# A change to a kernel

A Trainium2 kernel in Tile for eight cores. Each change is traced through the code before it is run; then its result is given, and at the end why.

## The inputs

From the reference program:

~~~python
D_MODEL = 1024
BATCH = 1
SEQ = 1024
DEPTH = 2
CHUNK = 64
N_MIXERS = 2
N_MLSTM = (DEPTH + 1) // 2
N_DIFF = DEPTH // 2
M_HEADS = 4
M_DK = D_MODEL // M_HEADS
M_DV = D_MODEL // M_HEADS
M_CONV = 4
M_IN_COLS = 2 * M_HEADS * M_DK + 2 * M_HEADS * M_DV + 2 * M_HEADS
D_HEADS = 8
D_HD = D_MODEL // (2 * D_HEADS)
D_VD = 2 * D_HD
D_IN_COLS = 3 * D_HEADS * D_VD
Q_BLOCK = 128
REL_BUCKETS = 32
REL_MAX_DIST = 128
D_FF = 2816
FFN_CONV = 3
LN_EPS = 1e-5
DEEPNORM_ALPHA = (2.0 * DEPTH) ** 0.25
DEEPNORM_BETA = (8.0 * DEPTH) ** -0.25
kernel_name = "hybrid_mlstm_diffattn_convffn_trunk"
_drawn_inputs = setup_float32
def setup_float32(seed: int = 0) -> dict:
    key = jax.random.key(0)
    ks = jax.random.split(key, 24)
    f32 = jnp.float32
    nrm = lambda k, shape, s: jax.random.normal(k, shape, f32) * s
    D = D_MODEL
    b_i = nrm(ks[7], (N_MLSTM, M_HEADS), 0.1)
    b_f = jnp.linspace(3.0, 6.0, M_HEADS, dtype=f32)[None, :] + nrm(ks[8], (N_MLSTM, M_HEADS), 0.1)
    return {
        "x": nrm(ks[0], (BATCH, SEQ, D), 1.0),
        "c": nrm(ks[1], (BATCH, D), 1.0),
        "w_ada": nrm(ks[2], (DEPTH, D, 6 * D), 0.1 * D ** -0.5),
        "b_ada": nrm(ks[3], (DEPTH, 6 * D), 0.02),
        "ln_g": 1.0 + nrm(ks[4], (DEPTH, 2, D), 0.02),
        "ln_b": nrm(ks[5], (DEPTH, 2, D), 0.02),
        "m_w_in": nrm(ks[6], (N_MLSTM, D, M_IN_COLS), D ** -0.5),
        "m_b_gate": jnp.concatenate([b_i, b_f], axis=-1),
        "m_conv_w": nrm(ks[9], (N_MLSTM, M_CONV, 2 * M_HEADS * M_DK), M_CONV ** -0.5),
        "m_conv_b": nrm(ks[10], (N_MLSTM, 2 * M_HEADS * M_DK), 0.02),
        "m_norm_g": 1.0 + nrm(ks[11], (N_MLSTM, M_HEADS * M_DV), 0.02),
        "m_w_out": nrm(ks[12], (N_MLSTM, M_HEADS * M_DV, D), DEEPNORM_BETA * (M_HEADS * M_DV) ** -0.5),
        "d_w_in": nrm(ks[13], (N_DIFF, D, D_IN_COLS), D ** -0.5),
        "d_lambda": nrm(ks[14], (N_DIFF, 4, D_HD), 0.1),
        "d_norm_g": 1.0 + nrm(ks[15], (N_DIFF, D_HEADS * D_VD), 0.02),
        "d_w_out": nrm(ks[16], (N_DIFF, D_HEADS * D_VD, D), DEEPNORM_BETA * (D_HEADS * D_VD) ** -0.5),
        "rel_bias": nrm(ks[17], (REL_BUCKETS, D_HEADS), 0.3),
        "f_w_up": nrm(ks[18], (DEPTH, D, 2 * D_FF), D ** -0.5),
        "f_conv_w": nrm(ks[19], (DEPTH, FFN_CONV, 2 * D_FF), FFN_CONV ** -0.5),
        "f_conv_b": nrm(ks[20], (DEPTH, 2 * D_FF), 0.02),
        "f_w_down": nrm(ks[21], (DEPTH, D_FF, D), DEEPNORM_BETA * D_FF ** -0.5),
    }
def setup_float32(seed=0):
    import zlib
    import numpy as np
    out = dict(_drawn_inputs(seed))
    spreads = {}
    factors = {'m_conv_b': 8.0, 'm_norm_g': 8.0, 'd_norm_g': 8.0, 'f_conv_b': 5.935}
    for name, (base, spread) in spreads.items():
        noise = np.random.default_rng([zlib.crc32(name.encode()), seed]).standard_normal(out[name].shape)
        drawn = base * np.exp(spread * noise) if base else spread * noise
        out[name] = __import__('jax').numpy.asarray(drawn.astype(out[name].dtype))
    for name, factor in factors.items():
        out[name] = (out[name] * factor).astype(out[name].dtype)
    return out
def setup_inputs():
    return {k: jnp.asarray(v).astype(jnp.bfloat16) for k, v in setup_float32(0).items()}
~~~

## The kernel

This version passes the check below. Parts that the changes do not touch are left out, as marked.

~~~python
import math
from contextlib import ExitStack
import numpy as np
import concourse.bass as bass
# ... lines 5 to 10 stand in the diff
ALPHA = 4.0 ** 0.25
LINIT = 0.8 - 0.6 * math.exp(-0.3)
EPS = 1e-5
NEG = -1e30
G8 = [list(range(8))]
# ... lines 16 to 35 left out
    oh[15] -= 1.0
    return oh
def _trineg():
    tri = np.where(np.arange(128)[:, None] > np.arange(128)[None, :], NEG, 0.0)
# ... lines 40 to 50 stand in the diff
            pass
def kernel(tc, ins, outs):
    nc = tc.nc
    out = outs[0]
    SP, PE, DVE, SC, PL = nc.sync, nc.tensor, nc.vector, nc.scalar, nc.gpsimd
    pid = nc.partition_id()
    head = pid // 2
    half = pid % 2
    rpar = (pid // 2) % 2
    order = {mybir.EngineType.PE, mybir.EngineType.Pool, mybir.EngineType.SP}
    with ExitStack() as es:
        cst = es.enter_context(tc.tile_pool(name="cst", bufs=1))
        wk = es.enter_context(tc.tile_pool(name="wk", bufs=2))
        rg = es.enter_context(tc.tile_pool(name="rg", bufs=1))
        pp = es.enter_context(tc.tile_pool(name="pp", bufs=1, space=bass.MemoryType.PSUM))
# ... lines 66 to 76 stand in the diff
            return rg.tile(shape, dt, name=name, offset=off)
        oh_d = nc.inline_tensor(_onehots(), name="relonehot")
        id_d = nc.inline_tensor(np.eye(128, dtype=np.float32), name="ident")
        pm = np.zeros((128, 128), np.float32)
# ... lines 81 to 87 left out
        sel_d = nc.inline_tensor(sel, name="parity")
        idb = cst.tile([128, 128], BF, name="idb")
        idf = cst.tile([128, 128], F32, name="idf")
        pmean = cst.tile([128, 128], F32, name="pmean")
        mk = cst.tile([128, 2, 128], F32, name="mk")
        self_ = cst.tile([1, 2, 128], F32, name="self")
        selb = cst.tile([1, 2, 128], BF, name="selb")
# ... lines 95 to 99 left out
        xt = [at(2048 * tb, [128, D], BF, f"x{tb}") for tb in range(8)]
        cT = cst.tile([128, 8], BF, name="cT")
        bA = cst.tile([128, 2], BF, name="bA")
        w0 = ins["m_w_in"][0]
        def wcols(start, n):
            return w0[:, bass.ds(start, n)].rearrange("(k p) n -> p k n", p=128)
        SP.dma_start(out=cT[:], in_=ins["c"][0, :].rearrange("(k p) -> p k", p=128))
# ... lines 107 to 112 stand in the diff
        wkT = at(63488, [128, 8, 256], BF, "wk")
        wv = at(67584, [128, 8, 258], BF, "wv")
        wo = at(71712, [128, 8, 256], BF, "wo")
        SP.dma_start(out=wv[:, :, 0:256], in_=wcols(2048 + head * 256, 256))
        for g in range(2):
            SP.dma_start(out=wv[:, :, 256 + g:257 + g], in_=wcols(4096 + 4 * g + head, 1))
        bg = cst.tile([128, 2, 1], BF, name="bg")
        SP.dma_start(out=bg[:], in_=ins["m_b_gate"][0].rearrange("(g h) -> g h", h=4)[:, bass.ds(head, 1)].partition_broadcast(128))
        SP.dma_start(out=wkT[:], in_=wcols(1024 + head * 256, 256))
        DVE.memset(pM[:], 0.0)
        SP.dma_start(out=pM[0:8, :], in_=ins["m_conv_w"][0].rearrange("j (s f) -> j s f", s=2)[:, :, bass.ds(head * 256, 256)])
        SP.dma_start(out=pM[8:10, :], in_=ins["m_conv_b"][0].rearrange("(s f) -> s f", s=2)[:, bass.ds(head * 256, 256)])
# ... lines 125 to 131 stand in the diff
        SP.dma_start(out=wo[:], in_=wcols(3072 + head * 256, 256))
        SP.dma_start(out=pA[0:4, :], in_=ins["b_ada"][0, bass.ds(pid * 512 + 2048, 512)].rearrange("(k p) -> k p", p=128))
        SP.dma_start(out=pA[4:10, :], in_=ins["b_ada"][1, bass.ds(pid * 768, 768)].rearrange("(k p) -> k p", p=128))
        SP.dma_start(out=pC[0:32, :], in_=ins["ln_g"].rearrange("l j (k p) -> (l j k) p", p=128))
        SP.dma_start(out=pC[32:64, :], in_=ins["ln_b"].rearrange("l j (k p) -> (l j k) p", p=128))
        wa2 = at(20480, [128, 8, 512], BF, "wa2")
        wa3 = at(28672, [128, 8, 768], BF, "wa3")
        SP.dma_start(out=wa2[:], in_=ins["w_ada"][0][:, bass.ds(pid * 512 + 2048, 512)].rearrange("(k p) n -> p k n", p=128))
        SP.dma_start(out=wa3[:], in_=ins["w_ada"][1][:, bass.ds(pid * 768, 768)].rearrange("(k p) n -> p k n", p=128))
        SP.dma_start(out=pmean[:], in_=pm_d[:])
        SP.dma_start(out=pF[0:12, :], in_=ins["f_conv_w"].rearrange("l j (s f) -> (l j) s f", s=2)[:, :, bass.ds(pid * 352, 352)])
        SP.dma_start(out=pF[12:16, :], in_=ins["f_conv_b"].rearrange("l (s f) -> (l s) f", s=2)[:, bass.ds(pid * 352, 352)])
        xres = []
        for X in range(2):
# ... lines 146 to 161 left out
        def load_wdn(l):
            wdn[l] = at(0, [128, 8, 3, D], BF, f"wdn{l}")
            for R in range(8):
# ... lines 165 to 167 left out
                ):
                    d = SP.dma_start(out=dst, in_=src)
                    tc.add_manual_dep(d.ins, last[0].name, mybir.DependencyInfo(mybir.DependencyClass.Sync, mybir.DependencyReason.DATA), reason="paced load")
                yield
        def load_ln(l, j):
            r = []
            for nm in ("ln_g", "ln_b"):
                t = cst.tile([128, 512], BF, name=nm, tag=nm, bufs=2)
                for hf in range(2):
                    SP.dma_start(out=t[hf * 64:hf * 64 + 64, :], in_=ins[nm][l, j, hf * 512:hf * 512 + 512].partition_broadcast(64))
                r.append(t)
            return r
        load_wout(0)
        load_wup(0)
        lnp0 = load_ln(0, 0)
# ... lines 183 to 190 stand in the diff
        PL.memset(one[:], 1.0)
        epsc = cst.tile([128, 2], F32, name="epsc")
        PL.memset(epsc[:], 0.0)
        PL.memset(epsc[:, 1:2], EPS)
        uT0 = at(75808, [128, 8, 1027], BF, "uT0")
        PL.memset(uT0[:, :, 0:3], 0.0)
# ... lines 197 to 199 left out
        def open_coll(outs_, n):
            state["g"] = tc.collective(replica_groups=G8, shared_outs=[t[:] for t in outs_], sems=n)
            state["cc"] = state["g"].__enter__()
            state["sems"] = list(state["cc"].sems)
        def close_coll():
            state["g"].__exit__(None, None, None)
        def send(dst, src, **pat):
            sm = state["sems"].pop(0)
            n = state["cc"].remote_dma_broadcast_einops(dst, src, remote_sem=sm, **pat)
            state["cc"].wait_inc(sm, n, acquire=[dst])
# ... lines 210 to 228 left out
        def xT(X):
            for k in range(8):
                p = mm(512, BF)
                for tb in range(4):
                    PE.transpose(p[:, tb * 128:tb * 128 + 128], xt[4 * X + tb][:, k * 128:k * 128 + 128], idb[:])
                o = uT0[:, k, 3 + X * 512:515 + X * 512]
                if k % 2:
                    SC.activation(o, p[:], ACT.Identity, bias=adaA[:, k:k + 1], scale=s0[:, k:k + 1])
                else:
                    DVE.tensor_scalar(o, p[:], s0[:, k:k + 1], adaA[:, k:k + 1], OP.mult, OP.add)
                yield
            for i in range(2):
                DVE.tensor_copy(uq[X][:, :, i, :], uT0[:, :, bass.ds(half * 128 + (X * 512 + i * 256), 131)])
# ... lines 242 to 260 left out
        def ada_rest():
# ... lines 262 to 276 left out
            coef = []
# ... lines 278 to 284 left out
            gates = []
            for i, g in enumerate((aL0[:, 0:8], aL0[:, 24:32], aL1[:, 16:24], aL1[:, 40:48])):
# ... lines 287 to 289 left out
                DVE.tensor_tensor(lo[:], g, hi[:], OP.subtract)
                gates.append((hi, lo))
            return coef, gates
        def gate_tile(hi, lo):
            p = mm()
            for k in range(8):
                o = p[(k // 4) * 64:(k // 4) * 64 + 64, (k % 4) * 128:(k % 4) * 128 + 128]
                for i, v in enumerate((hi, lo)):
                    PE.matmul(o, lhsT=v[:, k:k + 1].to_broadcast([128, 64]), rhs=idb[:], start=i == 0, stop=i == 1, skip_group_check=True)
# ... lines 299 to 304 stand in the diff
                    try:
                        next(g)
                    except StopIteration:
                        return
                yield
        def layer_norm(*a, **kw):
            return urgent(layer_norm_(*a, **kw))
        def layer_norm_(ybox, X, G1, lnp, coef, dst, final=False):
# ... lines 313 to 316 left out
            st = wk.tile([128, 6], F32, name="st", tag="st")
            DVE.bn_stats(st[:], z[:])
            mv = wk.tile([128, 2], F32, name="mv", tag="mv")
            DVE.bn_aggr(mv[:], st[:])
            DVE.scalar_tensor_tensor(mv[:, 1:2], mv[:, 0:1], mv[:, 0:1], mv[:, 1:2], OP.mult, OP.add)
            yield
            p = smt([128, 2])
            PE.matmul(p[:], lhsT=pmean[:], rhs=epsc[:], start=True, stop=False)
            PE.matmul(p[:], lhsT=pmean[:], rhs=mv[:], start=False, stop=True)
# ... lines 326 to 333 stand in the diff
                DVE.tensor_scalar(xh[:], z[:], ms[:, 0:1], ms[:, 3:4], OP.subtract, OP.mult)
                yield
                p = tpt()
                for c in range(4):
                    PE.transpose(p[:, c], xh[:, c * 128:(c + 1) * 128], idb[:])
                uo = wk.tile([128, 8, 64], BF, name="uo", tag="uo")
                cS, cB = coef
# ... lines 341 to 349 left out
            if final:
                DVE.tensor_tensor(xh[:], zf[:], lnp[1][:], OP.add)
                send(dst[:], xh[:], repeat="R p f -> S p R f")
            else:
                nx = cst.tile([128, 512], F32, name=f"xr{X}", tag=f"xr{X}")
                DVE.tensor_tensor(nx[:], zf[:], lnp[1][:], OP.add)
                xres[X] = nx
            yield
        def out_proj(l, X, lhs, ybox):
            y = mm()
# ... lines 360 to 366 stand in the diff
        for l in range(2):
            PL.memset(fhal[l][:], 0.0)
        def ffn_up(l, X, ug, hid):
            for b, (f0, n) in enumerate(FB):
                ys = []
                for s in range(2):
                    p = mm()
                    for k in range(8):
                        last[0] = PE.matmul(p[0:n, :], lhsT=wup[l][:, k, s * 352 + f0:s * 352 + f0 + n], rhs=ug[X][:, :, k, :], start=k == 0, stop=k == 7).ins
# ... lines 376 to 386 left out
                    if s == 1:
                        ge = f512()
                        SC.activation(ge[0:n, :], ys[1][0:n, :], ACT.Gelu)
                        act = wk.tile([128, 512], BF, name="act", tag="act", bufs=3)
                        DVE.tensor_tensor(act[0:n, :], ge[0:n, :], ys[0][0:n, :], OP.mult)
                        send(hid[X][b][:], act[0:n, :], rearrange="R p (S t) -> S p R t")
                    yield
        def ffn_down(l, X, hid, ybox):
            y = mm()
            for b, (_, n) in enumerate(FB):
# ... lines 397 to 403 stand in the diff
        qT = at(104736, [128, 2, 512], BF, "qT")
        V = at(106784, [128, 8, 257], BF, "V")
        P0 = [at(110912, [128, 4, 256], BF, "P0a"), at(112960, [128, 8, 256], BF, "P0b")]
        tho = [at(117056 + 1024 * X, [128, 2, 256], BF, f"tho{X}") for X in range(2)]
        nMb = [at(119104 + 1024 * X, [128, 256], F32, f"nMb{X}") for X in range(2)]
        nMd = [at(121152 + 2048 * X, [128, 2, 2, 128], F32, f"nMd{X}") for X in range(2)]
        rnM = at(125248, [1, 512], BF, "rnM")
        num = [at(126272 + 2080 * X, [128, 2, 257], F32, f"num{X}") for X in range(2)]
        rB = at(53248, [1, 512], F32, "rB")
        ra = at(55296, [1, 512], F32, "ra")
        rM = at(57344, [1, 512], F32, "rM")
        rfl = at(51200, [1, 512], F32, "rfl")
# ... lines 416 to 418 left out
        acol = cst.tile([128, 8], F32, name="acol")
        flo = [cst.tile([128, 2], F32, name=f"flo{X}") for X in range(2)]
# ... lines 421 to 427 left out
        def proj0(X):
# ... lines 429 to 438 left out
            with tc.high_priority():
                f = gt[:, :, 1]
                sm = wk.tile([128, 8], F32, name="smg", tag="smg")
# ... lines 442 to 461 left out
            def qblk(b):
                p = mm(262)
                for k in range(8):
                    last[0] = PE.matmul(p[:], lhsT=wqT[:, k, b * 128:b * 128 + 128], rhs=uq[X][:, k, :, :].rearrange("p i t -> p (i t)"), start=k == 0, stop=k == 7).ins
                w = [mpar(2 * j, b) for j in range(4)]
                xs = wk.tile([128, 2, 131], BF, name="qxs", tag="qxs")
                p3 = p[:].rearrange("p (i t) -> p i t", t=131)
                SC.copy(xs[:], p3)
                y = f512((128, 2, 128))
                SC.activation(y[:], p3[:, :, 3:131], ACT.Identity, bias=mpar(8, b), scale=w[3])
# ... lines 472 to 481 stand in the diff
                DVE.tensor_tensor_scan(rB[:], ones, row[0][:], carry[0], OP.mult, OP.add)
                DVE.tensor_tensor(ra[:], row[1][:], rB[:], OP.subtract)
                DVE.tensor_tensor_scan(rM[:], ones, ra[:], carry[1], OP.mult, OP.max)
                if X == 0:
                    DVE.tensor_copy(cr[:, 0:1], rB[:, 511:512])
                    DVE.tensor_copy(cr[:, 1:2], rM[:, 511:512])
# ... lines 488 to 519 stand in the diff
                p = mm(256)
# ... lines 521 to 526 stand in the diff
            for m in range(2 * X + 2):
                i0 = 1 if m == 2 * X + 1 else 0
                w = 256 - 128 * i0
                p = mm().rearrange("p (s n) -> p s n", s=2)
                W = wk.tile([128, 2, 256], BF, name="W", tag="W")
                for s in range(2):
                    sb = 2 * m + s
                    for b in range(2):
                        last[0] = PE.matmul(p[:, s, 0:w], lhsT=kT[:, b, sb * 128:sb * 128 + 128], rhs=qT[:, b, X * 256 + 256 - w:X * 256 + 256], start=b == 0, stop=b == 1).ins
                    a = acol[:, sb:sb + 1]
                    if m < 2 * X:
                        SC.activation(W[:, s, :], nMb[X][:], ACT.Exp, bias=a)
                    elif i0 == 0:
                        SC.activation(W[:, s, 0:128], nMd[X][:, 0, s], ACT.Exp, bias=a)
                        SC.activation(W[:, s, 128:256], nMb[X][:, 128:256], ACT.Exp, bias=a)
                    else:
                        SC.activation(W[:, s, 0:128], nMd[X][:, 1, s], ACT.Exp, bias=a)
                DVE.tensor_tensor(P0[X][:, 2 * m:2 * m + 2, 256 - w:256], p[:, :, 0:w], W[:, :, 0:w], OP.mult)
                yield
        def av0(X, hrecv):
            ssq = wk.tile([128, 4], F32, name="ssq", tag="ssq")
            for i in range(2):
                p = mm(257)
                n = 4 * X + 2 * i + 2
                for s in range(n):
                    last[0] = PE.matmul(p[:], lhsT=P0[X][:, s, i * 128:i * 128 + 128], rhs=V[:, s, :], start=s == 0, stop=s == n - 1).ins
                DVE.tensor_copy(num[X][:, i], p[:])
                jk = wk.tile([128, 256], BF, name="jk", tag="jk", bufs=1)
                SC.activation(jk[:], p[:, 0:256], ACT.Square, accum_out=ssq[:, i:i + 1])
                yield
            den = num[X][:, :, 256]
# ... lines 558 to 568 stand in the diff
            yield
            p = tpt()
            for b in range(2):
                for i in range(2):
                    PE.transpose(p[:, b * 2 + i], hs[:, i, b * 128:b * 128 + 128], idb[:])
            hT = wk.tile([128, 2, 2, 2, 2, 64], BF, name="hT0", tag="hT")
            for b in range(2):
                src = p[:, 2 * b:2 * b + 2].rearrange("p i (h t) -> p i h t", t=64)
                for jj in range(2):
                    if jj:
                        SC.activation(hT[:, :, jj, :, b], src, ACT.Copy, scale=mpar(10, b))
                    else:
                        DVE.tensor_scalar(hT[:, :, jj, :, b], src, mpar(10, b), None, OP.mult)
            send(hrecv[:], hT[:].rearrange("p i j h b t -> p (i j h b t)"), rearrange="R p (S f) -> S p R f")
# ... lines 583 to 629 stand in the diff
        tab = cst.tile([32, 1], BF, name="tab")
        SP.dma_start(out=tab[:], in_=ins["rel_bias"][:, bass.ds(pid, 1)])
        ohf = f512((32, 383))
        SP.dma_start(out=ohf[:], in_=oh_d[:])
        dl = wk.tile([128, 4, 64], BF, name="dl", tag="xh")
        SP.dma_start(out=dl[:], in_=ins["d_lambda"][0].partition_broadcast(128))
        def prep1():
            ohb = wk.tile([32, 383], BF, name="ohb", tag="fxs", bufs=3)
            DVE.tensor_copy(ohb[:], ohf[:])
            p = mm(383)
            PE.matmul(p[:], lhsT=tab[:].to_broadcast([32, 128]), rhs=ohb[:], start=True, stop=True)
            r = f512((128, 383))
            DVE.tensor_copy(r[:], p[:])
            sk = dr.tile([128 * 383], F32, name="skew")
            SP.dma_start(out=sk[:].rearrange("(p n) -> p n", n=383), in_=r[:])
            t = f512((128, 256))
            SP.dma_start(out=t[:], in_=sk[127:127 + 128 * 382].rearrange("(p n) -> p n", n=382)[:, 0:256])
            DVE.memset(t[0:64, 192:256], NEG)
            hi = cst.tile([128, 256], BF, name="dbias")
            DVE.tensor_copy(hi[:], t[:])
            lq = f512((128, 2, 64))
            DVE.tensor_tensor(lq[:], dl[:, 0:4:2], dl[:, 1:4:2], OP.mult)
            ls = cst.tile([128, 2], F32, name="ls")
            DVE.tensor_reduce(out=ls[:], in_=lq[:], op=OP.add, axis=AXX)
            SC.activation(ls[:], ls[:], ACT.Exp)
            nlam = cst.tile([128, 1], F32, name="nlam")
# ... lines 656 to 662 stand in the diff
        V1 = at(104544, [128, 8, 128], BF, "V1")
        Pc = [at(106592 + 4096 * i, [128, 2, 1024], BF, f"Pc{i}") for i in range(2)]
        pd = [at(114784 + 2048 * i, [128, 1024], BF, f"pd{i}") for i in range(2)]
        PTt = [at(118880 + 2048 * i, [128, 8, 128], BF, f"PTt{i}") for i in range(2)]
        oo = [at(122976 + 2048 * X, [128, 4, 128], F32, f"oo{X}") for X in range(2)]
        hs1 = [at(127072 + 1024 * X, [128, 4, 128], BF, f"hs1{X}") for X in range(2)]
        def proj1(X):
            t0 = X * 512
            u = u1[X]
            for blk in range(2):
                p = mm()
                for k in range(8):
                    last[0] = PE.matmul(p[:], lhsT=win1[:, k, blk * 128:blk * 128 + 128], rhs=u[:, k, :], start=k == 0, stop=k == 7).ins
                if blk == 0:
                    for c in range(2):
                        r = slice(c * 64, c * 64 + 64)
                        SC.activation(qz[r, c, t0:t0 + 512], p[r, :], ACT.Copy, scale=0.125)
                else:
                    SC.copy(kT1[:, t0:t0 + 512], p[:])
                yield
            p = mm()
            for tb in range(4):
                for k in range(8):
                    last[0] = PE.matmul(p[:, tb * 128:tb * 128 + 128], lhsT=u[:, k, tb * 128:tb * 128 + 128], rhs=win1[:, k, 256:384], start=k == 0, stop=k == 7, skip_group_check=True).ins
                if tb % 2:
                    yield
            SC.copy(V1[:, 4 * X:4 * X + 4, :], p[:].rearrange("p (a b) -> p a b", b=128))
        def attn1(X, hrecv):
            ssq = wk.tile([128, 4], F32, name="ssq", tag="ssq")
            rcp = {}
            def logits(g):
                kmax = (g + 1) * 128
# ... lines 695 to 698 left out
                sm = wk.tile([128, 2, 2], F32, name="sms", tag="sms", bufs=3)
                for c in range(2):
                    lhs = qz[:, c, g * 128:g * 128 + 128]
# ... lines 702 to 714 left out
                    else:
                        DVE.tensor_scalar(nm[:, c:c + 1], mx[:, c, 0:1], -1.0, None, OP.mult)
                    for i, (p, n0, n1) in enumerate(ps):
                        SC.activation(Pc[g % 2][:, c, n0:n1], p[:, 0:n1 - n0], ACT.Exp, bias=nm[:, c:c + 1], accum_out=sm[:, c, i:i + 1])
                s = wk.tile([128, 2], F32, name="s2", tag="s2", bufs=3)
                if nch == 2:
                    DVE.tensor_reduce(out=s[:], in_=sm[:], op=OP.add, axis=AXX)
                else:
                    DVE.tensor_copy(s[:], sm[:, :, 0])
                r = wk.tile([128, 4], F32, name="rcp", tag="rcp", bufs=3)
                DVE.reciprocal(r[:, 0:2], s[:])
                DVE.scalar_tensor_tensor(r[:, 2:3], s[:, 0:1], nlam[:], r[:, 1:2], OP.mult, OP.mult)
                DVE.scalar_tensor_tensor(pd[g % 2][:, 0:kmax], Pc[g % 2][:, 1, 0:kmax], r[:, 2:3], Pc[g % 2][:, 0, 0:kmax], OP.mult, OP.add)
                rcp[g] = r
            def values(g):
                tb = g % 4
                for q in range(g // 4 + 1):
                    n = min(4, g + 1 - 4 * q)
                    p = tpt()
                    for i in range(n):
                        PE.transpose(p[:, i], pd[g % 2][:, (4 * q + i) * 128:(4 * q + i + 1) * 128], idb[:])
                    if q == 0:
                        SC.copy(PTt[g % 2][:, 0:n], p[:, 0:n])
                    else:
                        DVE.tensor_copy(PTt[g % 2][:, 4:4 + n], p[:, 0:n])
                p = mm(128)
                for kb in range(g + 1):
                    last[0] = PE.matmul(p[:], lhsT=PTt[g % 2][:, kb], rhs=V1[:, kb, :], start=kb == 0, stop=kb == g).ins
                DVE.tensor_scalar(oo[X][:, tb], p[:], rcp[g][:, 0:1], None, OP.mult)
# ... lines 744 to 759 stand in the diff
            p = tpt()
            for tb in range(4):
                PE.transpose(p[:, tb], hs1[X][:, tb], idb[:])
            hT = wk.tile([128, 512], BF, name="hT1", tag="hT")
# ... lines 764 to 819 stand in the diff
~~~

## The check

Each version is built for the chip and then run in the instruction-level simulator with its race detector on. The run must end, and the outputs must be finite and agree with the reference within bounds. A version can fail by a data race, a semaphore race, a deadlock, NaN or inf, wrong values, a read of memory that it has not written, or a refusal by the build. The simulator fills memory that was never written with NaN and refuses most reads of bytes that still belong to an earlier tile. Tile gives a tile its slot at its first write; tiles of one tag take their slots in the order in which the code first writes them, while other ready work may be reordered; a deadlock over slots is found when the kernel is built.

## Change 1, to the kernel above

~~~diff
--- before.py
+++ after.py
@@ -5,6 +5,7 @@
 from concourse import mybir
 BF = mybir.dt.bfloat16
 F32 = mybir.dt.float32
+I32 = mybir.dt.int32
 ACT = mybir.ActivationFunctionType
 OP = mybir.AluOpType
 AXX = mybir.AxisListType.X
@@ -40,11 +41,6 @@
     mk = np.zeros((2, 128, 2, 128), np.float32)
     mk[0, :, 0], mk[0, :, 1], mk[1, :, 1] = tri, NEG, tri
     return mk
-def weave(main, side, every=1, after=0):
-    for i, _ in enumerate(main):
-        if i >= after and (i - after) % every == every - 1:
-            next(side, None)
-    run(side)
 def run(*gens):
     for g in gens:
         for _ in g:
@@ -66,11 +62,11 @@
         dr = es.enter_context(tc.tile_pool(name="dr", bufs=1, space=bass.MemoryType.DRAM))
         es.enter_context(tc.manual_schedule(engines=order))
         def mm(w=512, dt=F32):
-            return pp.tile([128, w], dt, name="mm", tag="mm", bufs=5)
+            return pp.tile([128, w], dt, name="mm", tag="mm", bufs=6)
         def tpt():
             return pp.tile([128, 4, 128], BF, name="tp", tag="tp", bufs=2)
         def smt(shape):
-            return pp.tile(shape, F32, name="sm", tag="sm")
+            return pp.tile(shape, F32, name="sm", tag="tp", bufs=2)
         def f512(shape=(128, 512)):
             return wk.tile(list(shape), F32, name="f", tag="f", bufs=6)
         def at(off, shape, dt, name):
@@ -107,6 +103,7 @@
         SC.dma_start(out=idf[:], in_=id_d[:])
         SP.dma_start(out=wa1[:], in_=ins["w_ada"][0][:, bass.ds(pid * 256, 256)].rearrange("(k p) n -> p k n", p=128))
         SC.dma_start(out=bA[:], in_=ins["b_ada"][0, bass.ds(pid * 256, 256)].rearrange("(k p) -> p k", p=128))
+        SC.dma_start(out=self_[:], in_=sel_d[bass.ds(half, 1)])
         for tb in range(4):
             SP.dma_start(out=xt[tb][:], in_=ins["x"][0, tb * 128:(tb + 1) * 128, :])
         wqT = at(59392, [128, 8, 256], BF, "wq")
@@ -125,7 +122,6 @@
         SP.dma_start(out=pM[10:11, :], in_=ins["m_norm_g"][0:1, bass.ds(head * 256, 256)])
         SP.dma_start(out=pM[11:12, 0:128], in_=ins["d_norm_g"][0:1, bass.ds(pid * 128, 128)])
         SP.dma_start(out=wqT[:], in_=wcols(head * 256, 256))
-        SP.dma_start(out=self_[:], in_=sel_d[bass.ds(half, 1)])
         SP.dma_start(out=mk[:], in_=mk_d[bass.ds(half, 1)].rearrange("o p j n -> (o p) j n"))
         for tb in range(4, 8):
             SP.dma_start(out=xt[tb][:], in_=ins["x"][0, tb * 128:(tb + 1) * 128, :])
@@ -183,8 +179,6 @@
         lnp1 = load_ln(0, 1)
         last = [None]
         DVE.tensor_copy(idb[:], idf[:])
-        mhalf = cst.tile([128, 4], F32, name="mhalf")
-        PL.memset(mhalf[:], -0.5)
         ln64 = cst.tile([128, 1], F32, name="ln64")
         PL.memset(ln64[:], math.log(64.0))
         one = cst.tile([1, 1], F32, name="one")
@@ -299,6 +293,19 @@
             t = cst.tile([128, 512], F32, name="G1", tag="G1", bufs=2)
             SC.activation(t[:], p[:], ACT.Copy, bias=1.0)
             return t
+        def rsqrt(y, h, n):
+            i = wk.tile([128, 4], I32, name="nwi", tag="nwi")
+            t = wk.tile([128, 4], F32, name="nwt", tag="nwt")
+            i, t = i[:, 0:n], t[:, 0:n]
+            DVE.tensor_scalar(i, h.bitcast(I32), 1, None, OP.logical_shift_right)
+            DVE.tensor_scalar(y.bitcast(I32), i, -1.0, float(0x5EF759DF), OP.mult, OP.add)
+            for _ in range(2):
+                if n == 1:
+                    DVE.scalar_tensor_tensor(t, y, y, h, OP.mult, OP.mult)
+                else:
+                    DVE.tensor_tensor(t, y, y, OP.mult)
+                    DVE.tensor_tensor(t, t, h, OP.mult)
+                DVE.scalar_tensor_tensor(y, t, 1.5, y, OP.subtract, OP.mult)
         def urgent(g):
             while True:
                 with tc.high_priority():
@@ -326,8 +333,8 @@
             ms = wk.tile([128, 4], F32, name="ms", tag="ms")
             DVE.tensor_copy(ms[:, 0:2], p[:])
             DVE.scalar_tensor_tensor(ms[:, 2:3], ms[:, 0:1], ms[:, 0:1], ms[:, 1:2], OP.mult, OP.subtract)
-            DVE.tensor_scalar(ms[:, 2:3], ms[:, 2:3], -1.0, EPS, OP.mult, OP.max)
-            PL.tensor_tensor(ms[:, 3:4], ms[:, 2:3], mhalf[:, 0:1], OP.pow)
+            DVE.tensor_scalar(ms[:, 2:3], ms[:, 2:3], -0.5, 0.5 * EPS, OP.mult, OP.max)
+            rsqrt(ms[:, 3:4], ms[:, 2:3], 1)
             xh = wk.tile([128, 512], BF, name="xh", tag="xh")
             zf = f512()
             if not final:
@@ -360,7 +367,7 @@
             for k in range(8):
                 for hf in range(2):
                     last[0] = PE.matmul(y[hf * 64:hf * 64 + 64, :], lhsT=lhs(k), rhs=wout[l][:, k, hf * 512:hf * 512 + 512], start=k == 0, stop=k == 7, skip_group_check=True).ins
-                if k % 4 == 3:
+                if k == 3:
                     yield
             ybox.append(y)
         fhal = [cst.tile([128, 6, 2], BF, name=f"fhal{l}") for l in range(2)]
@@ -397,7 +404,7 @@
                 for R in range(8):
                     for hf in range(2):
                         last[0] = PE.matmul(y[hf * 64:hf * 64 + 64, :], lhsT=hid[X][b][:, R], rhs=wdn[l][0:n, R, b, hf * 512:hf * 512 + 512], start=b + R == 0, stop=b == 2 and R == 7, skip_group_check=True).ins
-                    if R % 4 == 3:
+                    if R % 4 == 3 and b * 8 + R < 23:
                         yield
             ybox.append(y)
         kT = at(100640, [128, 2, 1024], BF, "kT")
@@ -472,10 +479,34 @@
                 for j in range(3):
                     DVE.scalar_tensor_tensor(y[:], xs[:, :, j:j + 128], w[j], y[:], OP.mult, OP.add)
                 silu2(qT[:, b, X * 256:X * 256 + 256], y[:].rearrange("p i t -> p (i t)"), 256)
+            def place_gates():
+                with tc.high_priority():
+                    mp = mm(256)
+                    for i in range(2):
+                        for jj in range(2):
+                            c0 = (2 * i + jj) * 128
+                            PE.matmul(mp[:, i * 128:i * 128 + 128], lhsT=selb[0:1, jj, :], rhs=rnM[:, c0:c0 + 128], start=jj == 0, stop=jj == 1, skip_group_check=True)
+                    SC.copy(nMb[X][:], mp[:])
+                    DVE.tensor_tensor(
+                        nMd[X][:],
+                        mp[:].rearrange("p (i t) -> p i t", t=128).unsqueeze(2).to_broadcast([128, 2, 2, 128]),
+                        mk[:].unsqueeze(1).to_broadcast([128, 2, 2, 128]),
+                        OP.add,
+                    )
+                    cp = smt([128, 8])
+                    for tb in range(4):
+                        PE.transpose(cp[:, tb:tb + 1], ra[:, tb * 128:tb * 128 + 128], idf[0:1, 0:1])
+                    for i in range(2):
+                        for jj in range(2):
+                            c0 = (2 * i + jj) * 128
+                            PE.matmul(cp[:, 4 + i:5 + i], lhsT=rfl[:, c0:c0 + 128], rhs=self_[0:1, jj, 0:1], start=jj == 0, stop=jj == 1, skip_group_check=True)
+                    DVE.tensor_copy(acol[:, X * 4:X * 4 + 4], cp[:, 0:4])
+                    SC.activation(flo[X][:], cp[:, 4:6], ACT.Exp, bias=ln64[:])
             kblk(0)
             yield
+            qblk(0)
             with tc.high_priority():
-                row = [pp.tile([1, 512], F32, name="mm", tag="mm", bufs=5) for _ in range(2)]
+                row = [pp.tile([1, 512], F32, name="mm", tag="mm", bufs=6) for _ in range(2)]
                 for i in range(2):
                     for tb in range(4):
                         PE.transpose(row[i][:, tb * 128:tb * 128 + 128], sm[:, i * 4 + tb:i * 4 + tb + 1], idf[:])
@@ -488,32 +519,9 @@
                     carry[0], carry[1] = cr[:, 0:1], cr[:, 1:2]
                 DVE.tensor_scalar(rnM[:], rM[:], -1.0, None, OP.mult)
                 DVE.tensor_tensor(rfl[:], rnM[:], rB[:], OP.subtract)
-            qblk(0)
             yield
             kblk(1)
             yield
-            with tc.high_priority():
-                mp = mm(256)
-                for i in range(2):
-                    for jj in range(2):
-                        c0 = (2 * i + jj) * 128
-                        PE.matmul(mp[:, i * 128:i * 128 + 128], lhsT=selb[0:1, jj, :], rhs=rnM[:, c0:c0 + 128], start=jj == 0, stop=jj == 1, skip_group_check=True)
-                SC.copy(nMb[X][:], mp[:])
-                DVE.tensor_tensor(
-                    nMd[X][:],
-                    mp[:].rearrange("p (i t) -> p i t", t=128).unsqueeze(2).to_broadcast([128, 2, 2, 128]),
-                    mk[:].unsqueeze(1).to_broadcast([128, 2, 2, 128]),
-                    OP.add,
-                )
-                cp = smt([128, 8])
-                for tb in range(4):
-                    PE.transpose(cp[:, tb:tb + 1], ra[:, tb * 128:tb * 128 + 128], idf[0:1, 0:1])
-                for i in range(2):
-                    for jj in range(2):
-                        c0 = (2 * i + jj) * 128
-                        PE.matmul(cp[:, 4 + i:5 + i], lhsT=rfl[:, c0:c0 + 128], rhs=self_[0:1, jj, 0:1], start=jj == 0, stop=jj == 1, skip_group_check=True)
-                DVE.tensor_copy(acol[:, X * 4:X * 4 + 4], cp[:, 0:4])
-                SC.activation(flo[X][:], cp[:, 4:6], ACT.Exp, bias=ln64[:])
             qblk(1)
             yield
             for i in range(2):
@@ -521,6 +529,8 @@
                 for k in range(8):
                     last[0] = PE.matmul(p[:], lhsT=uq[X][:, k, i, 3:131], rhs=wo[:, k, :], start=k == 0, stop=k == 7).ins
                 SC.activation(tho[X][:, i, :], p[:], ACT.Tanh, scale=0.5)
+                if i == 0:
+                    place_gates()
                 yield
             DVE.tensor_scalar(tho[X][:], tho[X][:], 1.0, None, OP.add)
         def scores0(X):
@@ -558,11 +568,11 @@
             dd = wk.tile([128, 2], F32, name="dd", tag="dd")
             DVE.scalar_tensor_tensor(dd[:], den, -1.0, den, OP.mult, OP.max)
             DVE.tensor_tensor(dd[:], dd[:], flo[X][:], OP.max)
-            DVE.scalar_tensor_tensor(dd[:], dd[:], EPS, dd[:], OP.mult, OP.mult)
-            DVE.tensor_scalar(ssq[:, 0:2], ssq[:, 0:2], 1.0 / 256, 1e-36, OP.mult, OP.max)
+            DVE.scalar_tensor_tensor(dd[:], dd[:], 0.5 * EPS, dd[:], OP.mult, OP.mult)
+            DVE.tensor_scalar(ssq[:, 0:2], ssq[:, 0:2], 0.5 / 256, 1e-36, OP.mult, OP.max)
             DVE.tensor_tensor(dd[:], dd[:], ssq[:, 0:2], OP.add)
             rs = wk.tile([128, 4], F32, name="rs", tag="rs")
-            PL.tensor_tensor(rs[:, 0:2], dd[:], mhalf[:, 0:2], OP.pow)
+            rsqrt(rs[:, 0:2], dd[:], 2)
             hs = wk.tile([128, 2, 256], BF, name="hs0", tag="uo")
             for i in range(2):
                 DVE.scalar_tensor_tensor(hs[:, i], num[X][:, i, 0:256], rs[:, i:i + 1], tho[X][:, i], OP.mult, OP.mult)
@@ -583,47 +593,50 @@
             yield
         def take_h0(hrecv):
             t = wk.tile([128, 4, 128], BF, name="hsel", tag="hsel")
-            DVE.tensor_copy(t[:], hrecv[:].rearrange("p (h j) f -> p h j f", j=2)[:, :, bass.ds(rpar, 1), :].rearrange("p h j f -> p h (j f)"))
+            PL.tensor_copy(t[:], hrecv[:].rearrange("p (h j) f -> p h j f", j=2)[:, :, bass.ds(rpar, 1), :].rearrange("p h j f -> p h (j f)"))
             return lambda k: t[:, k // 2, (k % 2) * 64:(k % 2) * 64 + 64]
         params()
         DVE.tensor_scalar(pBs[:, 10:23:12], pBs[:, 10:23:12], 0.5, None, OP.mult)
-        weave(proj0(0), xT(1))
+        def chain(*gens):
+            for g in gens:
+                yield from g
+        def sched(main, plan):
+            for i, _ in enumerate(main):
+                for g in plan.get(i, ()):
+                    if callable(g):
+                        g()
+                    else:
+                        next(g, None)
+        xb = xT(1)
+        sched(proj0(0), {i: (xb,) for i in range(10)})
         coef, gates = ada_rest()
         fparams()
         close_coll()
         hrA = at(49152, [128, 8, 128], BF, "hrA")
         open_coll([hrA], 1)
-        pB_ = proj0(1)
-        def both(*gens):
-            live = list(gens)
-            while live:
-                for g in list(live):
-                    if next(g, live) is live:
-                        live.remove(g)
-                yield
-        def early_a():
-            yield from scores0(0)
-            yield from urgent(av0(0, hrA))
+        box = {}
+        def mk_g(n, i):
+            def f():
+                box[n] = gate_tile(*gates[i])
+            return f
         paced = load_wdn(0)
-        weave(pB_, both(early_a(), paced))
+        scA, avA = scores0(0), urgent(av0(0, hrA))
+        sched(proj0(1), {0: (paced,), 1: (paced, scA), 2: (paced, scA), 3: (paced,), 4: (avA,), 5: (paced, avA), 6: (mk_g("G1", 0),), 7: (avA,), 8: (paced,), 9: (paced,)})
+        run(avA)
         close_coll()
         hrB = at(51200, [128, 8, 128], BF, "hrB")
         ug = [at(59392 + 8192 * X, [128, 8, 8, 64], BF, f"ug0{X}") for X in range(2)]
         hid = [[at(53248 + 1024 * (3 * X + b), [n, 8, 64], BF, f"hid0{X}{b}") for b, (_, n) in enumerate(FB)] for X in range(2)]
         u1 = [at(75808 + 8192 * X, [128, 8, 512], BF, f"u1{X}") for X in range(2)]
         open_coll([hrB, *ug, *hid[0], *hid[1], *u1], 11)
-        def second(*gens):
-            for g in gens:
-                yield from g
-        yA, yB = [], []
-        with tc.high_priority():
-            lhs = take_h0(hrA)
-        G1 = gate_tile(*gates[0])
-        run(out_proj(0, 0, lhs, yA))
-        lnA = layer_norm(yA, 0, G1, lnp0, coef[0], ug[0])
-        weave(second(scores0(1), urgent(av0(1, hrB))), lnA, 1)
-        G2 = gate_tile(*gates[1])
-        run(paced)
+        def oproj_ln(l, X, lhs_, G, lnp, cf, dst):
+            y = []
+            yield from out_proj(l, X, lhs_(), y)
+            yield from layer_norm(y, X, G, lnp, cf, dst)
+        def down_ln(l, X, hid_, G, lnp, cf, dst, final=False):
+            y = []
+            yield from ffn_down(l, X, hid_, y)
+            yield from layer_norm(y, X, G, lnp, cf, dst, final)
         win1 = at(92256, [128, 8, 384], BF, "win1")
         for s in range(3):
             SP.dma_start(out=win1[:, :, s * 128:s * 128 + 128], in_=ins["d_w_in"][0][:, bass.ds(pid * 128 + s * 1024, 128)].rearrange("(k p) n -> p k n", p=128))
@@ -656,7 +669,6 @@
             DVE.tensor_tensor(nlam[:], ls[:, 1:2], ls[:, 0:1], OP.subtract)
             DVE.tensor_scalar(nlam[:], nlam[:], -LINIT, None, OP.add)
             return hi, nlam
-        dbias, nlam = prep1()
         qz = at(98400, [128, 2, 1024], BF, "qz")
         PL.memset(qz[:], 0.0)
         kT1 = at(102496, [128, 1024], BF, "kT1")
@@ -744,16 +756,21 @@
                 jk = wk.tile([128, 256], BF, name="jk", tag="jk", bufs=1)
                 SC.activation(jk[:, 0:128], oo[X][:, tb], ACT.Square, accum_out=ssq[:, tb:tb + 1])
             g0 = 4 * X
-            for tb in range(4):
+            logits(g0)
+            yield
+            logits(g0 + 1)
+            yield
+            for tb in range(2, 4):
                 logits(g0 + tb)
                 yield
-                if tb:
-                    values(g0 + tb - 1)
-                    yield
+                values(g0 + tb - 2)
+                yield
+            values(g0 + 2)
+            yield
             values(g0 + 3)
-            DVE.tensor_scalar(ssq[:], ssq[:], 1.0 / 128, EPS, OP.mult, OP.add)
+            DVE.tensor_scalar(ssq[:], ssq[:], 0.5 / 128, 0.5 * EPS, OP.mult, OP.add)
             rs = wk.tile([128, 4], F32, name="rs", tag="rs")
-            PL.tensor_tensor(rs[:], ssq[:], mhalf[:], OP.pow)
+            rsqrt(rs[:], ssq[:], 4)
             for tb in range(4):
                 DVE.tensor_scalar(hs1[X][:, tb], oo[X][:, tb], rs[:, tb:tb + 1], None, OP.mult)
             yield
@@ -764,56 +781,66 @@
             DVE.tensor_scalar(hT[:], p[:].rearrange("p a b -> p (a b)"), mpar(11, 0), 1.0 - LINIT, OP.mult, OP.mult)
             send(hrecv[:], hT[:], rearrange="R p (S t) -> S p R t")
             yield
-        with tc.high_priority():
-            lhs = take_h0(hrB)
-        def down_b(l, hid_, X, G, lnp, cf, dst, final=False):
-            y = []
-            yield from ffn_down(l, X, hid_, y)
-            yield from layer_norm(y, X, G, lnp, cf, dst, final)
-        def oproj_ln(l, X, lhs_, G, lnp, cf, dst):
-            y = []
-            yield from out_proj(l, X, lhs_, y)
-            yield from layer_norm(y, X, G, lnp, cf, dst)
-        weave(ffn_up(0, 0, ug, hid), oproj_ln(0, 1, lhs, G1, lnp0, coef[0], ug[1]), 1, after=1)
+        def do_prep():
+            box["p"] = prep1()
+        lnA = oproj_ln(0, 0, lambda: take_h0(hrA), box["G1"], lnp0, coef[0], ug[0])
+        avB = urgent(av0(1, hrB))
+        sched(chain(scores0(1), avB), {1: (lnA,), 2: (lnA, paced), 3: (), 4: (lnA,), 5: (lnA, mk_g("G2", 1), do_prep)})
+        run(lnA)
+        run(paced)
+        dbias, nlam = box["p"]
+        lnB = oproj_ln(0, 1, lambda: take_h0(hrB), box["G1"], lnp0, coef[0], ug[1])
+        dA = down_ln(0, 0, hid, box["G2"], lnp1, coef[1], u1[0])
+        sched(ffn_up(0, 0, ug, hid), {2: (lnB,), 3: (lnB,), 5: (lnB,)})
         load_wout(1)
         lnp2 = load_ln(1, 0)
-        y = []
-        run(ffn_down(0, 0, hid, y))
-        weave(ffn_up(0, 1, ug, hid), layer_norm(y, 0, G2, lnp1, coef[1], u1[0]), 1, after=0)
+        next(dA)
+        run(lnB)
+        for _ in range(5):
+            next(dA)
+        sched(ffn_up(0, 1, ug, hid), {1: (dA,), 2: (dA,)})
+        run(dA)
         load_wup(1)
-        G3 = gate_tile(*gates[2])
-        y = []
-        run(ffn_down(0, 1, hid, y))
-        lnB = layer_norm(y, 1, G2, lnp1, coef[1], u1[1])
-        weave(proj1(0), lnB)
-        lnp3 = load_ln(1, 1)
-        close_coll()
+        mk_g("G3", 2)()
+        lnp3 = None
+        dB = down_ln(0, 1, hid, box["G2"], lnp1, coef[1], u1[1])
+        run(proj1(0))
+        for _ in range(6):
+            next(dB)
         hr = [at(49152 + 1024 * X, [128, 8, 64], BF, f"hr1{X}") for X in range(2)]
         hid = [[at(53248 + 1024 * (3 * X + b), [n, 8, 64], BF, f"hid1{X}{b}") for b, (_, n) in enumerate(FB)] for X in range(2)]
         ug = [at(59392 + 8192 * X, [128, 8, 8, 64], BF, f"ug1{X}") for X in range(2)]
-        open_coll([*hr, *ug, *hid[0], *hid[1]], 10)
+        gth = [at(75808 + 8192 * X, [128, 8, 512], BF, f"gth{X}") for X in range(2)]
+        def swap():
+            close_coll()
+            open_coll([hr[0]], 1)
+        atA = attn1(0, hr[0])
         paced = load_wdn(1)
-        weave(attn1(0, hr[0]), paced, 2)
-        run(proj1(1))
-        G4 = gate_tile(*gates[3])
-        weave(attn1(1, hr[1]), oproj_ln(1, 0, lambda k: hr[0][:, k], G3, lnp2, coef[2], ug[0]), 1, after=1)
-        weave(ffn_up(1, 0, ug, hid), oproj_ln(1, 1, lambda k: hr[1][:, k], G3, lnp2, coef[2], ug[1]), 1, after=1)
-        y = []
-        run(ffn_down(1, 0, hid, y))
-        gth = [at(75808 + 8192 * X, [128, 8, 512], BF, f"gth{X}") for X in range(2)]
+        sched(atA, {1: (dB,), 3: (dB, dB, swap), 4: (paced,), 5: (paced,), 6: (paced,)})
+        lnp3 = load_ln(1, 1)
+        sched(proj1(1), {0: (paced,), 1: (mk_g("G4", 3),), 2: (paced,)})
+        close_coll()
+        open_coll([hr[1], *ug, *hid[0], *hid[1], *gth], 11)
+        lnA = oproj_ln(1, 0, lambda: lambda k: hr[0][:, k], box["G3"], lnp2, coef[2], ug[0])
+        upA = ffn_up(1, 0, ug, hid)
+        sched(attn1(1, hr[1]), {0: (lnA,), 1: (lnA,), 2: (paced,), 3: (lnA,), 4: (lnA, paced), 5: (lnA, paced), 6: (), 7: (upA,)})
+        run(paced)
+        lnB = oproj_ln(1, 1, lambda: lambda k: hr[1][:, k], box["G3"], lnp2, coef[2], ug[1])
+        dA = down_ln(1, 0, hid, box["G4"], lnp3, None, gth[0], True)
+        sched(upA, {1: (lnB,), 2: (lnB,), 4: (lnB,)})
+        next(dA)
+        run(lnB)
+        for _ in range(5):
+            next(dA)
         def store(X):
             for hf in range(2):
                 (SP if hf else SC).dma_start(
                     out=out[0, X * 512:X * 512 + 512, hf * 512:hf * 512 + 512].rearrange("(r t) f -> t r f", t=64),
                     in_=gth[X][hf * 64:hf * 64 + 64, :, :],
                 )
-        run(ffn_up(1, 1, ug, hid))
-        close_coll()
-        open_coll(gth, 2)
-        run(layer_norm(y, 0, G4, lnp3, None, gth[0], final=True))
-        y = []
-        run(ffn_down(1, 1, hid, y))
+        sched(ffn_up(1, 1, ug, hid), {1: (dA,)})
+        run(dA)
+        run(down_ln(1, 1, hid, box["G4"], lnp3, None, gth[1], True))
         store(0)
-        run(layer_norm(y, 1, G4, lnp3, None, gth[1], final=True))
         store(1)
         close_coll()
~~~

### Trace

1. Hunks in order, no judgement.
 - `I32` is added and `weave` removed.
 - `mm` goes from 5 to 6 buffers; `smt` moves from tag "sm" to "tp" (2 buffers).
 - The `self_` load moves from SP to the SC queue, earlier.
 - `mhalf` goes; `rsqrt` (DVE, int32 views) replaces three Pool `pow` operations, with inputs halved.
 - `out_proj` yields once; `ffn_down` drops its last yield.
 - `proj0`: `place_gates` is emitted after the first `wo` block; `qblk(0)` goes before the row transposes.
 - `take_h0` copies on Pool.
 - `sched` plans replace weaves; `prep1` is deferred through `do_prep`.
 - `attn1`: `values` lags `logits` by two groups instead of one.
 - Layer 1: three collectives (u1 and earlier, then `hr[0]`, then 11 outputs including `gth`).

2. PSUM. "mm" 6 + "tp" 2 = 8 banks; before, 5 + 2 + 1 = 8. The Trainium skill's PSUM page gives 8 banks of 2 KiB. An `smt` tile of [128,8] fp32 and a `tpt` tile of 4*128*2 = 1024 bytes each fit one bank. Could sharing "tp" block? In `layer_norm_` the small tile is freed by `DVE.tensor_copy(ms[:, 0:2], p[:])`, which needs no later transpose. In `place_gates`, `cp` is freed by a DVE copy and an SC Exp, which depend only on earlier work. Closed.

3. `rsqrt` arithmetic. In layer norm `ms[:,2:3]` is minus (the variance plus `EPS`), then `-0.5` with a floor of `0.5 * EPS` gives h = x/2. The usual constant 0x5F3759DF less 0x400000 (one exponent step, halved) is 0x5EF759DF, which matches. The fp32 multiply-add on integers near 2^29 loses a few low bits only, harmless for a seed. Each round computes (h*y*y - 1.5)*y, flipping the sign; two rounds restore it. In `av0`, `0.5 * EPS` and `0.5 / 256` both halve; in `attn1`, `0.5 / 128` and `0.5 * EPS` do too. The shift acts on int32 views, where the skill's raw-bit section says shifts are exact. For n of 2 and 4 the two-operation form uses matching shapes. Values are right.

4. `self_` on SC: the destination is declared above, and SC already issues a DMA with a `pid` offset (`bA`). `selb`'s writer is in left-out lines; the new load is earlier in the code than the old one.

5. `take_h0` on Pool reads SBUF and writes SBUF, so the PSUM prohibition does not apply. `hrB` is sent by the end of `chain(scores0(1), avB)`: four score yields, then av0 to exhaustion, before `lnB` first evaluates `take_h0(hrB)`. Closed.

6. `proj0` and `xT(1)`. Does `xT(1)` finish without a trailing run? It needs nine `next` calls: eight k yields, then the `uq` copy. The visible part of `proj0` has six yields, at `kblk(0)`, the rows, `kblk(1)`, `qblk(1)` and two wo blocks. Lines 429 to 438 are left out, so the total cannot be counted; the plan's ten entries agree with four more there. Open only on unseen lines.

7. Score and av stages. `scores0(0)` has two trips (m = 0, 1) and gets two `next` calls before `avA` starts. `place_gates` for X = 0 is traced inside `proj0(0)`, so `nMb[0]`, `acol` and `flo[0]` precede their readers. For X = 1, `ra`, `rfl` and `rnM` are overwritten after `place_gates` of X = 0 in trace order. Closed.

8. Deferred `prep1`. `dl` holds one of two "xh" slots and `ohf` one of six "f" slots until index 5. `lnA` takes the other "xh" slot once at index 4; the next `xh` belongs to `lnB`, after `do_prep`. `box["p"]` is read after that sched. No slot cycle is found.

9. Early `load_ln(1, 0)`. It reuses `lnp0`'s slots while `run(lnB)` still has to read `lnp[1]`. SP then waits for those DVE reads. Do they need a later SP load? They need `z`, mean and scale, already traced; the transposes use `xh` and `idb`, and `dA`'s matmuls use `hid` and `wdn`, loaded before. No cycle. `G3` replaces `G1` after `lnB`; `G4` replaces `G2` after `dB`.

10. `dB` and the collectives. `ffn_down` now yields five times (b*8+R = 3, 7, 11, 15, 19). Six `next` calls reach the first layer-norm yield; one at index 1 of `atA` and two at index 3 finish the send into `u1[1]` before `swap`, given no hidden yield. Outputs counted: first set 1+2+6+2 = 11, then 1, then 1+2+6+2 = 11. The `hr[0]` send is after index 3, in the one-output set. `gth[1]` overlays `u1[1]`, whose readers in `proj1(1)` are traced before that `open_coll`. Closed on printed lines.

11. The lag in `attn1`. Buffers: `pd = [at(114784 + 2048 * i, [128, 1024], BF, f"pd{i}") for i in range(2)]`, two only, unchanged. `logits(g)` ends with a write of `pd[g % 2][:, 0:kmax]`; `values(g)` transposes `pd[g % 2]`. By hand for X = 0:
 - logits(0) writes pd[0], 0:128.
 - logits(1) writes pd[1], 0:256.
 - tb = 2: logits(2) writes pd[0], 0:384; then values(0) reads pd[0], 0:128.
 - tb = 3: logits(3) writes pd[1], 0:512; then values(1) reads pd[1], 0:256.
 - values(2) reads pd[0]; values(3) reads pd[1].
 Is group 0's data still in pd[0] when values(0) reads it? No: logits(2) has overwritten columns 0:128. In the old order, logits(0), logits(1), values(0), logits(2), the two buffers sufficed.

12. Could Tile's tracking rescue step 11? It keeps accesses in traced order; values(0) is traced after logits(2), so its read depends on the newer write. `pd[0]` is one fixed tile, not a fresh tile per group, so no third slot appears. The accesses are ordered, so no race; the bytes are written by the same tile, so no stale-tile refusal. `rcp` has three buffers and still supplies group 0's own factors. For X = 1, g = 4..7, groups 4 and 5 read the weights of 6 and 7.

13. Size of the error. Query blocks 0, 1, 4 and 5 get other queries' weights: block 0 uses block 2's probabilities over key block 0, not masked for block 0. The RMS normalization afterwards repairs only a row's scale, not its direction. `d_norm_g` is scaled by 8 in the inputs, so this mixer branch is large beside the residual. Everything stays finite: the probabilities are finite, and the reciprocals come from real sums.

14. Weighing. The unseen yield counts of steps 6 and 10 are possible doubts only. The overwrite of `pd` follows from printed lines on every schedule and corrupts half the query blocks of the second layer. The forecast is a run that ends with finite outputs differing widely from the reference.

Verdict before the run: it gives wrong values (chance of passing: 2 in 100).

### Result

The version deadlocked.

~~~text
concourse.bass_interp.DeadlockException: Deadlock detected!
Tile qz_1021 (needed by I-1022, InstMemset from kernel.py::673) is waiting for a slot of tag 'offset=98400 bytes=4096 bufs=1 align_bytes=32' of pool 'rg' (bufs=1); live tiles on the bytes of that tag's free slots: kT_309.
If tiles on the same bytes must be live at the same time, give one of them other bytes, for example with offset= or a larger ring window.
Core 0, ins I-1054, InstTensorCopy from kernel.py::596 deadlocked waiting for instruction I-1022, InstMemset from kernel.py::673 to start in instruction I-1054
Core 0, ins I-1056, InstMatmult from kernel.py::369 deadlocked waiting for instruction I-1054, InstTensorCopy from kernel.py::596 to complete in instruction I-1056
Core 0, ins I-1057, InstMatmult from kernel.py::369 deadlocked waiting for instruction I-1054, InstTensorCopy from kernel.py::596 to complete in instruction I-1057
Core 0, ins I-1057, InstMatmult from kernel.py::369 deadlocked waiting for instruction I-1056, InstMatmult from kernel.py::369 to start in instruction I-1057
Core 0, ins I-1058, InstMatmult from kernel.py::369 deadlocked waiting for instruction I-1056, InstMatmult from kernel.py::369 to start in instruction I-1058
Core 0, ins I-1059, InstMatmult from kernel.py::369 deadlocked waiting for instruction I-1057, InstMat
~~~

## Trying a fix

The message (cut at its end) says that `PL.memset(qz[:], 0.0)` (I-1022) waits for bytes held by `kT`. `qz` covers 98400 to 102496, `kT` 100640 to 104736. `kT` is last read by `scores0(1)`, now traced after the memset. Pool and PE keep code order: the Pool copy of `take_h0(hrA)` (I-1054) stands behind the memset, `out_proj` matmuls (I-1056, I-1057) wait for it, and the remaining `scores0(1)` matmuls stand behind those. Moving `scores0(1)` below the memset, with `take_h0` on Pool, closed the cycle. The memset must follow that schedule. Separately, step 11 is right about `pd`: lagging `values` by two keeps three groups alive in two tiles. A third tile keeps the lag; widths of 896, 1024 and 768 suffice for groups modulo 3.

~~~diff
--- before.py
+++ after.py
@@ -671,12 +671,11 @@
             return hi, nlam
         qz = at(98400, [128, 2, 1024], BF, "qz")
-        PL.memset(qz[:], 0.0)
         kT1 = at(102496, [128, 1024], BF, "kT1")
         V1 = at(104544, [128, 8, 128], BF, "V1")
         Pc = [at(106592 + 4096 * i, [128, 2, 1024], BF, f"Pc{i}") for i in range(2)]
-        pd = [at(114784 + 2048 * i, [128, 1024], BF, f"pd{i}") for i in range(2)]
-        PTt = [at(118880 + 2048 * i, [128, 8, 128], BF, f"PTt{i}") for i in range(2)]
-        oo = [at(122976 + 2048 * X, [128, 4, 128], F32, f"oo{X}") for X in range(2)]
-        hs1 = [at(127072 + 1024 * X, [128, 4, 128], BF, f"hs1{X}") for X in range(2)]
+        pd = [at(o, [128, n], BF, f"pd{i}") for i, (o, n) in enumerate(((114784, 896), (116576, 1024), (118624, 768)))]
+        PTt = [at(120160 + 2048 * i, [128, 8, 128], BF, f"PTt{i}") for i in range(2)]
+        oo = [at(124256 + 2048 * X, [128, 4, 128], F32, f"oo{X}") for X in range(2)]
+        hs1 = [at(128352 + 1024 * X, [128, 4, 128], BF, f"hs1{X}") for X in range(2)]
         def proj1(X):
             t0 = X * 512
@@ -737,5 +736,5 @@
                 DVE.reciprocal(r[:, 0:2], s[:])
                 DVE.scalar_tensor_tensor(r[:, 2:3], s[:, 0:1], nlam[:], r[:, 1:2], OP.mult, OP.mult)
-                DVE.scalar_tensor_tensor(pd[g % 2][:, 0:kmax], Pc[g % 2][:, 1, 0:kmax], r[:, 2:3], Pc[g % 2][:, 0, 0:kmax], OP.mult, OP.add)
+                DVE.scalar_tensor_tensor(pd[g % 3][:, 0:kmax], Pc[g % 2][:, 1, 0:kmax], r[:, 2:3], Pc[g % 2][:, 0, 0:kmax], OP.mult, OP.add)
                 rcp[g] = r
             def values(g):
@@ -745,5 +744,5 @@
                     p = tpt()
                     for i in range(n):
-                        PE.transpose(p[:, i], pd[g % 2][:, (4 * q + i) * 128:(4 * q + i + 1) * 128], idb[:])
+                        PE.transpose(p[:, i], pd[g % 3][:, (4 * q + i) * 128:(4 * q + i + 1) * 128], idb[:])
                     if q == 0:
                         SC.copy(PTt[g % 2][:, 0:n], p[:, 0:n])
@@ -790,4 +789,5 @@
         run(paced)
         dbias, nlam = box["p"]
+        PL.memset(qz[:], 0.0)
         lnB = oproj_ln(0, 1, lambda: take_h0(hrB), box["G1"], lnp0, coef[0], ug[1])
         dA = down_ln(0, 0, hid, box["G2"], lnp1, coef[1], u1[0])
~~~

The memset now follows every read of `kT` on PE and the `hrA` copy on Pool, yet precedes `proj1(0)`, so the cycle is gone. Three `pd` tiles take 5376 bytes against 4096, and `hs1` ends at 130400, below the 130432 where `num` ended. A tile in left-out lines between 129120 and 130400 is the new risk, though unlikely beside `num`. Yield counts resting on left-out lines, or a further hidden slot cycle, remain possible. Chance of passing: 80 in 100.

The patched version passed the check.

The run confirms that the patched version ends with values in bounds; it was not run on a chip. The later memset cures the deadlock and gives up nothing, since it could never start before `scores0(1)` had made its last read of `kT`. No run tested the `pd` hunk alone, so the passing run does not prove it was needed, though the printed order supports it. Calling `values` before `logits` would also mend `pd`, at the price of the changed lag.

## Why change 1 failed

The deciding rule comes from `order` and the message together: a first write on an engine kept in code order holds back everything later on that engine until the overlapped tile is released. The readers that release it must therefore not wait for anything behind that write.

Before the change, the memset came after the weave that drains `scores0(1)`, and `take_h0` ran on DVE, which `order` does not name.

On a chip. The build stops while the instructions are being ordered, so no program exists and nothing reaches a chip.

The trace in hindsight. No step visited `PL.memset(qz[:], 0.0)`. Step 5 took up the Pool copy but tested only PSUM access and the arrival of `hrB`, then closed. It did not look at the copy's neighbours on Pool, although `order` lists that engine. Comparing the end of `qz` with the start of `kT`, noting that the memset's place was now before `sched(chain(scores0(1), avB), ...)`, and following the Pool copy to the `out_proj` matmuls ahead of the later score matmuls on PE, would have shown the cycle. Step 8 stood beside the line when it treated the deferred `prep1`, yet searched only for slot cycles in "xh" and "f"; step 9 looked for a cycle only through the SP loads of `load_ln(1, 0)`.

Step 11 is sound in itself: `values(0)` would read what `logits(2)` wrote into `pd[0]`. Its wrong values were never seen in a run, since the build stopped first, and the patched version no longer has that overwrite. Step 14 erred in forecasting a run at all.

To carry over. When a copy moves onto an engine kept in code order, or the uses of a tile move below the first write that takes its bytes, list the first writes on that engine and what follows each. For each of them, check that the last users of the tile whose bytes it takes do not wait, directly or through another engine's order, for anything behind that write.
